# Dummy identity transposes on TensorE between router logits, ranking, list building and gate transposes

A Trainium2 kernel in raw Bass, reviewed for correctness before it was run.

## The reference

~~~python
import math
import jax, jax.numpy as jnp
from jax import lax
import numpy as np
D_MODEL = 1024
BATCH = 1
SEQ = 512
DEPTH = 1
CHUNK = 64
MIX_WIDTH = D_MODEL
ATTN_WIDTH = MIX_WIDTH // 2
ATTN_HEAD_DIM = 64
ATTN_HEADS = ATTN_WIDTH // ATTN_HEAD_DIM
ATTN_KV_HEADS = max(1, ATTN_HEADS // 4)
ATTN_GROUP = ATTN_HEADS // ATTN_KV_HEADS
WINDOW = 128
WIN_CHUNKS = WINDOW // CHUNK
DN_WIDTH = MIX_WIDTH - ATTN_WIDTH
DN_HEAD_DIM = 128
DN_HEADS = DN_WIDTH // DN_HEAD_DIM
DN_CONV_WIDTH = 4
N_EXPERTS = 32
TOP_K = 4
D_FF = D_MODEL
SWIGLU_LIMIT = 7.0
SWIGLU_ALPHA = 1.702
MOE_BLOCK = 128
NORM_EPS = 1e-6
IN_SIZES = (ATTN_HEADS * ATTN_HEAD_DIM, ATTN_KV_HEADS * ATTN_HEAD_DIM, ATTN_KV_HEADS * ATTN_HEAD_DIM,
            DN_WIDTH, DN_WIDTH, DN_WIDTH, DN_WIDTH, DN_HEADS, DN_HEADS)
IN_WIDTH = sum(IN_SIZES)
IN_SPLITS = tuple(int(s) for s in np.cumsum(IN_SIZES)[:-1])
kernel_name = "hybrid_swa_sink_gdn_moe_block"
def rms_norm(x, w):
    xf = x.astype(jnp.float32)
    y = xf * lax.rsqrt(jnp.mean(xf * xf, axis=-1, keepdims=True) + NORM_EPS)
    return (y * w.astype(jnp.float32)).astype(x.dtype)
def l2_norm(x):
    return x * lax.rsqrt(jnp.sum(x * x, axis=-1, keepdims=True) + NORM_EPS)
def swa_sink_attention(q, k, v, sinks):
    Bsz, S = q.shape[0], q.shape[1]
    nc = S // CHUNK
    qc = q.reshape(Bsz, nc, CHUNK, ATTN_KV_HEADS, ATTN_GROUP, ATTN_HEAD_DIM)
    kc = k.reshape(Bsz, nc, CHUNK, ATTN_KV_HEADS, ATTN_HEAD_DIM)
    vc = v.reshape(Bsz, nc, CHUNK, ATTN_KV_HEADS, ATTN_HEAD_DIM)
    def band(t):
        parts = [jnp.pad(t, ((0, 0), (j, 0), (0, 0), (0, 0), (0, 0)))[:, :nc]
                 for j in range(WIN_CHUNKS - 1, -1, -1)]
        return jnp.concatenate(parts, axis=2)
    kb, vb = band(kc), band(vc)
    shift = jnp.repeat(jnp.arange(WIN_CHUNKS - 1, -1, -1), CHUNK)
    valid = jnp.arange(nc)[:, None] >= shift[None, :]
    s = jnp.einsum('bnqhgd,bnkhd->bnhgqk', qc, kb).astype(jnp.float32) * (ATTN_HEAD_DIM ** -0.5)
    s = jnp.where(valid[None, :, None, None, None, :], s, -jnp.inf)
    sink = jnp.broadcast_to(
        sinks.astype(jnp.float32).reshape(ATTN_KV_HEADS, ATTN_GROUP)[None, None, :, :, None, None],
        s.shape[:-1] + (1,))
    p = jax.nn.softmax(jnp.concatenate([s, sink], axis=-1), axis=-1)[..., :-1]
    o = jnp.einsum('bnhgqk,bnkhd->bnqhgd', p.astype(v.dtype), vb)
    return o.reshape(Bsz, S, ATTN_HEADS * ATTN_HEAD_DIM)
def causal_depthwise_conv(x, w):
    return lax.conv_general_dilated(
        x, w[:, None, :].astype(x.dtype), window_strides=(1,),
        padding=[(DN_CONV_WIDTH - 1, 0)], dimension_numbers=('NWC', 'WIO', 'NWC'),
        feature_group_count=x.shape[-1])
def chunked_gated_delta_rule(q, k, v, g, beta):
    Bsz, S, H, Dk = q.shape
    Dv = v.shape[-1]
    nc = S // CHUNK
    def chunks(t):
        return jnp.moveaxis(t.reshape((Bsz, nc, CHUNK, H) + t.shape[3:]), 3, 1)
    q = chunks(q) * (Dk ** -0.5)
    k = chunks(k)
    v = chunks(v)
    beta = chunks(beta)
    g = jnp.cumsum(chunks(g), axis=-1)
    tri = jnp.tril(jnp.ones((CHUNK, CHUNK), dtype=bool))
    tri_strict = jnp.tril(jnp.ones((CHUNK, CHUNK), dtype=bool), -1)
    decay = jnp.exp(jnp.where(tri, g[..., :, None] - g[..., None, :], -jnp.inf))
    k_beta = k * beta[..., None]
    lower = jnp.where(tri_strict, jnp.einsum('bhncd,bhnsd->bhncs', k_beta, k) * decay, 0.0)
    eye = jnp.eye(CHUNK, dtype=jnp.float32)
    rhs = jnp.concatenate([v * beta[..., None], k_beta * jnp.exp(g)[..., None]], axis=-1)
    sol = lax.linalg.triangular_solve(lower + eye, rhs, left_side=True, lower=True,
                                      unit_diagonal=True)
    u, w = sol[..., :Dv], sol[..., Dv:]
    intra = jnp.where(tri, jnp.einsum('bhncd,bhnsd->bhncs', q, k) * decay, 0.0)
    q_decayed = q * jnp.exp(g)[..., None]
    g_last = g[..., -1]
    k_to_end = k * jnp.exp(g_last[..., None] - g)[..., None]
    def step(state, xs):
        q_c, k_c, u_c, w_c, intra_c, gl_c = xs
        v_new = u_c - jnp.einsum('bhck,bhkv->bhcv', w_c, state)
        o_c = (jnp.einsum('bhck,bhkv->bhcv', q_c, state)
               + jnp.einsum('bhcs,bhsv->bhcv', intra_c, v_new))
        state = state * jnp.exp(gl_c)[..., None, None] + jnp.einsum('bhck,bhcv->bhkv', k_c, v_new)
        return state, o_c
    xs = tuple(jnp.moveaxis(t, 2, 0) for t in (q_decayed, k_to_end, u, w, intra, g_last))
    state0 = jnp.zeros((Bsz, H, Dk, Dv), jnp.float32)
    _, o = lax.scan(step, state0, xs)
    return jnp.transpose(o, (1, 0, 3, 2, 4)).reshape(Bsz, S, H, Dv)
def gated_deltanet(dq, dk, dv, dz, db, da, conv_w, a_log, dt_bias, out_norm_w):
    Bsz, S = dq.shape[0], dq.shape[1]
    qkv = jax.nn.silu(causal_depthwise_conv(jnp.concatenate([dq, dk, dv], axis=-1), conv_w))
    q, k, v = jnp.split(qkv.astype(jnp.float32), 3, axis=-1)
    hs = (Bsz, S, DN_HEADS, DN_HEAD_DIM)
    q = l2_norm(q.reshape(hs))
    k = l2_norm(k.reshape(hs))
    v = v.reshape(hs)
    beta = jax.nn.sigmoid(db.astype(jnp.float32))
    g = -jnp.exp(a_log.astype(jnp.float32)) * jax.nn.softplus(
        da.astype(jnp.float32) + dt_bias.astype(jnp.float32))
    o = chunked_gated_delta_rule(q, k, v, g, beta)
    o = rms_norm(o, out_norm_w) * jax.nn.silu(dz.astype(jnp.float32).reshape(hs))
    return o.reshape(Bsz, S, DN_WIDTH).astype(dq.dtype)
def clamped_swiglu_expert(xb, w_gu, b_gu, w_down, b_down):
    gu = xb @ w_gu + b_gu
    gate = jnp.minimum(gu[:, :D_FF], SWIGLU_LIMIT)
    up = jnp.clip(gu[:, D_FF:], -SWIGLU_LIMIT, SWIGLU_LIMIT)
    act = (up + 1.0) * (gate * jax.nn.sigmoid(gate * SWIGLU_ALPHA))
    return act @ w_down + b_down
def moe_ffn(h, router_w, router_b, w_gu, b_gu, w_down, b_down):
    Bsz, S, D = h.shape
    T = Bsz * S
    P = T * TOP_K
    ht = h.reshape(T, D)
    logits = (ht @ router_w).astype(jnp.float32) + router_b.astype(jnp.float32)
    top_val, top_idx = lax.top_k(logits, TOP_K)
    gates = jax.nn.softmax(top_val, axis=-1)
    pair_expert = top_idx.reshape(P).astype(jnp.int32)
    pair_token = jnp.arange(P, dtype=jnp.int32) // TOP_K
    pair_gate = gates.reshape(P)
    order = jnp.argsort(pair_expert)
    sorted_expert = pair_expert[order]
    counts = jnp.bincount(pair_expert, length=N_EXPERTS)
    padded = (counts + MOE_BLOCK - 1) // MOE_BLOCK * MOE_BLOCK
    start = jnp.cumsum(counts) - counts
    pstart = jnp.cumsum(padded) - padded
    dest = pstart[sorted_expert] + jnp.arange(P, dtype=jnp.int32) - start[sorted_expert]
    n_rows = P + N_EXPERTS * MOE_BLOCK
    n_blocks = n_rows // MOE_BLOCK
    row_token = jnp.zeros((n_rows,), jnp.int32).at[dest].set(pair_token[order])
    row_gate = jnp.zeros((n_rows,), jnp.float32).at[dest].set(pair_gate[order])
    block_expert = jnp.minimum(
        jnp.searchsorted(jnp.cumsum(padded), jnp.arange(n_blocks) * MOE_BLOCK, side='right'),
        N_EXPERTS - 1).astype(jnp.int32)
    xb = ht[row_token].reshape(n_blocks, MOE_BLOCK, D)
    def run_block(args):
        xb_i, e = args
        return clamped_swiglu_expert(xb_i, w_gu[e], b_gu[e], w_down[e], b_down[e])
    yb = lax.map(run_block, (xb, block_expert)).reshape(n_rows, D)
    y = jnp.zeros((T, D), jnp.float32).at[row_token].add(yb.astype(jnp.float32) * row_gate[:, None])
    return y.reshape(Bsz, S, D).astype(h.dtype)
def setup_inputs(seed: int = 0) -> dict:
    key = jax.random.key(seed)
    ks = jax.random.split(key, 18)
    f32 = jnp.float32
    L = DEPTH
    nrm = lambda k, s: jax.random.normal(k, s, f32)
    x = nrm(ks[0], (BATCH, SEQ, D_MODEL))
    norm_mix_w = 1.0 + 0.02 * nrm(ks[1], (L, D_MODEL))
    w_in = nrm(ks[2], (L, D_MODEL, IN_WIDTH)) * D_MODEL ** -0.5
    attn_q_norm_w = 1.0 + 0.02 * nrm(ks[3], (L, ATTN_HEAD_DIM))
    attn_k_norm_w = 1.0 + 0.02 * nrm(ks[4], (L, ATTN_HEAD_DIM))
    attn_sinks = 0.5 * nrm(ks[5], (L, ATTN_HEADS))
    dn_conv_w = nrm(ks[6], (L, DN_CONV_WIDTH, 3 * DN_WIDTH)) * DN_CONV_WIDTH ** -0.5
    dn_a_log = jnp.log(jax.random.uniform(ks[7], (L, DN_HEADS), f32, 1.0, 16.0))
    dt = jnp.exp(jax.random.uniform(ks[8], (L, DN_HEADS), f32, math.log(1e-3), math.log(1e-1)))
    dn_dt_bias = dt + jnp.log(-jnp.expm1(-dt))
    dn_out_norm_w = 1.0 + 0.02 * nrm(ks[9], (L, DN_HEAD_DIM))
    w_out = nrm(ks[10], (L, MIX_WIDTH, D_MODEL)) * MIX_WIDTH ** -0.5
    norm_ffn_w = 1.0 + 0.02 * nrm(ks[11], (L, D_MODEL))
    router_w = nrm(ks[12], (L, D_MODEL, N_EXPERTS)) * D_MODEL ** -0.5
    router_b = 0.01 * nrm(ks[13], (L, N_EXPERTS))
    expert_w_gate_up = nrm(ks[14], (L, N_EXPERTS, D_MODEL, 2 * D_FF)) * D_MODEL ** -0.5
    expert_b_gate_up = 0.01 * nrm(ks[15], (L, N_EXPERTS, 2 * D_FF))
    expert_w_down = nrm(ks[16], (L, N_EXPERTS, D_FF, D_MODEL)) * D_FF ** -0.5
    expert_b_down = 0.01 * nrm(ks[17], (L, N_EXPERTS, D_MODEL))
    return {"x": x, "norm_mix_w": norm_mix_w, "w_in": w_in, "attn_q_norm_w": attn_q_norm_w,
            "attn_k_norm_w": attn_k_norm_w, "attn_sinks": attn_sinks, "dn_conv_w": dn_conv_w,
            "dn_a_log": dn_a_log, "dn_dt_bias": dn_dt_bias, "dn_out_norm_w": dn_out_norm_w,
            "w_out": w_out, "norm_ffn_w": norm_ffn_w, "router_w": router_w, "router_b": router_b,
            "expert_w_gate_up": expert_w_gate_up, "expert_b_gate_up": expert_b_gate_up,
            "expert_w_down": expert_w_down, "expert_b_down": expert_b_down}
def reference(x, norm_mix_w, w_in, attn_q_norm_w, attn_k_norm_w, attn_sinks, dn_conv_w,
              dn_a_log, dn_dt_bias, dn_out_norm_w, w_out, norm_ffn_w, router_w, router_b,
              expert_w_gate_up, expert_b_gate_up, expert_w_down, expert_b_down):
    Bsz, S, _ = x.shape
    h = x
    for l in range(DEPTH):
        u = rms_norm(h, norm_mix_w[l])
        proj = u @ w_in[l]
        aq, ak, av, dq, dk, dv, dz, db, da = jnp.split(proj, IN_SPLITS, axis=-1)
        aq = rms_norm(aq.reshape(Bsz, S, ATTN_HEADS, ATTN_HEAD_DIM), attn_q_norm_w[l])
        ak = rms_norm(ak.reshape(Bsz, S, ATTN_KV_HEADS, ATTN_HEAD_DIM), attn_k_norm_w[l])
        av = av.reshape(Bsz, S, ATTN_KV_HEADS, ATTN_HEAD_DIM)
        attn_out = swa_sink_attention(aq, ak, av, attn_sinks[l])
        dn_out = gated_deltanet(dq, dk, dv, dz, db, da, dn_conv_w[l], dn_a_log[l],
                                dn_dt_bias[l], dn_out_norm_w[l])
        h = h + jnp.concatenate([attn_out, dn_out], axis=-1) @ w_out[l]
        h = h + moe_ffn(rms_norm(h, norm_ffn_w[l]), router_w[l], router_b[l],
                        expert_w_gate_up[l], expert_b_gate_up[l],
                        expert_w_down[l], expert_b_down[l])
    return h
_drawn_inputs = setup_inputs
def setup_inputs(seed=0):
    import zlib
    import numpy as np
    out = dict(_drawn_inputs(seed))
    spreads = {}
    factors = {'attn_q_norm_w': 5.147,
     'attn_k_norm_w': 6.252,
     'attn_sinks': 8.0,
     'expert_b_gate_up': 8.0,
     'expert_b_down': 8.0,
     'dn_out_norm_w': 2.697,
     'router_b': 3.101}
    for name, (base, spread) in spreads.items():
        noise = np.random.default_rng([zlib.crc32(name.encode()), seed]).standard_normal(out[name].shape)
        drawn = base * np.exp(spread * noise) if base else spread * noise
        out[name] = __import__('jax').numpy.asarray(drawn.astype(out[name].dtype))
    for name, factor in factors.items():
        out[name] = (out[name] * factor).astype(out[name].dtype)
    return out
~~~

## The kernel before

This version passed the check below.

Parts that the change does not touch are left out, as marked.

~~~python
from contextlib import ExitStack
import numpy as np
import concourse.bass as bass
from concourse import mybir
from concourse.alu_op_type import AluOpType as ALU
ACT = mybir.ActivationFunctionType
AX = mybir.AxisListType
F32 = mybir.dt.float32
I32 = mybir.dt.int32
U32 = mybir.dt.uint32
P = 128
D = 1024
S = 512
NT = S // P
KD = D // P
HA, DH, KV = 8, 64, 2
HP = HA // KV
CH = 64
NCH = S // CH
HD = 4
NE, TOPK = 32, 4
EPS = 1e-6
BT = 32
MAXB = S * TOPK // BT + NE
QW = 256
ROWS = S * 4
PAD_ROW = ROWS
NC = QW // 32
LIMIT, ALPHA = 7.0, 1.702
SLABS = [(0, 256), (256, 256), (512, 256), (2304, 260), (2564, 260)] + [(768 + 256 * i, 256) for i in range(6)]
SLABW = 260
NSL = 3
TOKU = 5 * NT
CHU = 12
LEVELS = [2, 4, 8, 16, 32, 64]
def hybrid_block(nc, x, norm_mix_w, w_in, qn_w, kn_w, sinks, conv_w, a_log, dt_bias, out_norm_w, w_out,
                 norm_ffn_w, router_w, router_b, w_gu, b_gu, w_dn, b_dn, out):
    ctx = ExitStack()
    with ctx:
        def sb(name, cols, dt=F32):
            return ctx.enter_context(nc.sbuf_tensor(name, [P, cols], dt))
        sems = {}
        def S_(name):
            if name not in sems:
                sems[name] = ctx.enter_context(nc.semaphore(name))
            return sems[name]
        acc_d = out.rearrange("t (j n) -> (t j) n", j=4)
        hn_d = nc.dram_tensor("hn_scratch", (ROWS, QW), F32).ap()
        WE = [sb("W0", 24576), sb("W1", 24576)]
        W0, W1 = WE
        GUW = [w[:, 0:16384].rearrange("p (k n) -> p k n", k=KD) for w in WE]
        DNW = [w[:, 16384:24576].rearrange("p (k n) -> p k n", k=KD) for w in WE]
        ident = sb("ident", P)
        XG = sb("XG", QW)
        XT = sb("XT", 2 * P)
        GU = sb("GU", 2 * QW)
        SIG = sb("SIG", QW)
        AT = sb("AT", 2 * P)
        Y = sb("Y", QW)
        BGU = [sb("BGU0", 2 * QW), sb("BGU1", 2 * QW)]
        BDN = [sb("BDN0", QW), sb("BDN1", QW)]
        IDX = sb("IDX", MAXB + 1, U32)
        IDXC = sb("IDXC", 2, U32)
        IDXS = sb("IDXS", 1, U32)
        LASTB = sb("LASTB", NE + 1, I32)
        GATE = sb("GATE", 4 * TOPK)
        SM = sb("SM", 416)
        def small(at, n):
            return SM[:, at:at + n]
        SSX, RSX = small(0, 4), small(4, 4)
        SSA, RNA = small(8, 40), small(48, 40)
        MXS, MNEG, ESK, DEN, RDEN = [small(88 + 4 * i, 4) for i in range(5)]
        SKT = small(108, 4)
        KWT = small(112, 64)
        AL, DTB = small(176, 4), small(180, 4)
        GV, SPT, SPM = small(184, 16), small(200, 16), small(216, 16)
        BETA = small(232, 16)
        GC, GLC = small(248, 16), small(264, 16)
        NGC = small(200, 16)
        EG, EGD, EGL = small(280, 16), small(296, 16), small(312, 16)
        SSQ, RSQ = small(328, 32), small(360, 32)
        SSO, RSO = small(392, 16), small(392, 16)
        SSH, RSH = small(408, 4), small(412, 4)
        FWT = small(112, KD)
        X = W0[:, 0:4096].rearrange("p (t n) -> p t n", t=NT)
        CV = [W0[:, 512 * i:512 * i + 512] for i in range(2)]
        SG = [W0[:, 1024 + 512 * i:1536 + 512 * i] for i in range(2)]
        ST = [W0[:, 2048 + 512 * i:2560 + 512 * i] for i in range(2)]
        SGZ = [W0[:, 3072:3584], W0[:, 3584:4096]]
        UT = W0[:, 4096:8192].rearrange("p (k n) -> p k n", k=KD)
        SL = [W0[:, 8192 + i * KD * SLABW:8192 + (i + 1) * KD * SLABW].rearrange("p (k n) -> p k n", k=KD) for i in range(NSL)]
        AQ = W0[:, 14432:17504].rearrange("p (t n) -> p t n", t=NT)
        QNT = W0[:, 17504:19552].rearrange("p (c h q) -> p c h q", c=NCH, h=HP)
        KNT = W0[:, 19552:20064]
        AVS = W0[:, 20064:20448].rearrange("p (i n) -> p i n", i=3)
        MSK = [W0[:, 20480 + P * i:20608 + P * i] for i in range(7)]
        TRIU = W0[:, 21376:21504]
        ONES = W0[:, 21504:21632]
        NEGM = W0[:, 21632:21760]
        STATE = W0[:, 21760:22272]
        WO1 = W0[:, 16384:20480].rearrange("p (k n) -> p k n", k=4)
        QTM, KTM, VTM = [W1[:, 2048 * i:2048 * i + 2048].rearrange("p (t h n) -> p t h n", t=NT, h=HD)
                         for i in range(3)]
        OB = W1[:, 4096:6144].rearrange("p (t n) -> p t n", t=NT)
        WO0 = W1[:, 0:4096].rearrange("p (k n) -> p k n", k=4)
        DZ = W1[:, 6144:8224].rearrange("p (t n) -> p t n", t=NT)
        CAT = W1[:, 20480:24576].rearrange("p (k n) -> p k n", k=KD)
# ... lines 108 to 114 left out
        B = [{n: slot(i, c) for i, n in enumerate(names)} for c in range(NT)]
        for b in B:
            b.update(INT=b["KH"], CT=b["KB"], P1=b["QN"], USOL=b["QE"], U=b["KHT"], T=b["KBT"], WT=b["QNT"], VN=b["DEC"])
        STATES = [STATE, B[0]["T"]]
        QNB = [W1[:, 8224 + 640 * i:8864 + 640 * i] for i in range(2)]
        PB = [W1[:, 9504 + 512 * i:10016 + 512 * i] for i in range(2)]
        PT = W1[:, 10528:11040]
        SQA = W1[:, 11040:11680]
        NW = W1[:, 11680:12704]
        CWR = W1[0:48, 12704:12832]
        CW = W0[:, 23808:23856]
        ZNW = W0[:, 23856:23984]
        SQD = SGZ
        HNT = [W1[:, 4096 + D * i:4096 + D * i + D].rearrange("p (k n) -> p k n", k=KD) for i in range(2)]
        HN = [W1[:, 6144 + D * i:6144 + D * i + D] for i in range(2)]
        H = [W1[:, at:at + D] for at in (9216, 10240, 11264, 8192)]
        FW = W0[:, 22272:23296]
        RW = W0[:, 23296:23552].rearrange("p (k n) -> p k n", k=KD)
        RB = W0[:, 23552:23584]
        LG = W0[:, 23584:23712].rearrange("p (t n) -> p t n", t=NT)
        MX8 = W0[:, 23712:23744].rearrange("p (t n) -> p t n", t=NT)
        MI8 = W0[:, 23744:23776].bitcast(U32).rearrange("p (t n) -> p t n", t=NT)
        MIF = W0[:, 23776:23808].rearrange("p (t n) -> p t n", t=NT)
        RT = W0[:, 20480:22272]
        OH = RT[:, 0:512].rearrange("p (t k e) -> p t k e", t=NT, k=TOPK)
        MASK = RT[:, 512:640].rearrange("p (t e) -> p t e", t=NT)
        IO32 = RT[:, 640:672]
        IOB = RT[:, 800:800 + MAXB + 1]
        ONE32 = RT[:, 900:932]
        STRU = RT[:, 932:1060]
        ONER = RT[:, 1060:1188]
        TOKM = RT[:, 1188:1192]
        PJ, PM4 = RT[:, 1192:1193], RT[:, 1193:1194]
        PJI, PMI = RT[:, 1194:1195].bitcast(I32), RT[:, 1195:1196].bitcast(I32)
        LPAD = RT[:, 1428:1428 + MAXB + 1]
        RK, TPOS, BLK = [RT[:, 1196 + 16 * i:1212 + 16 * i] for i in range(3)]
        RKI = RT[:, 1276:1292].bitcast(I32)
        NBF, BEF, BSF = [RT[:, 1292 + 32 * i:1324 + 32 * i] for i in range(3)]
        NBI = RT[:, 1388:1420].bitcast(I32)
        GSUM, GREC = RT[:, 1420:1424], RT[:, 1424:1428]
        MSUM = RT[:, 1556:1620].rearrange("p (t e) -> p t e", t=2)
        BASE = RT[:, 1620:1748].rearrange("p (t e) -> p t e", t=NT)
        LISTS = W1[:, 20480:24576]
        OHB = LISTS[:, 0:512].rearrange("p (t k e) -> p t k e", t=NT, k=TOPK)
# ... lines 159 to 161 left out
        GATEB = ident[:, 0:MAXB + 1]
        XGV = XG[:, :].rearrange("p (f c) -> p c f", c=NC)
        XTV = XT[:, :].rearrange("p (c f) -> p c f", c=NC)
        ACTV = GU[:, 0:QW].rearrange("p (f c) -> p c f", c=NC)
        ATV = AT[:, :].rearrange("p (c f) -> p c f", c=NC)
        PS = [ctx.enter_context(nc.psum_tensor(f"PS{i}", [P, 512], F32))[:, :] for i in range(4)]
        PSC = ctx.enter_context(nc.psum_tensor("PSC", [P, 2, 512], F32))
        PS += [PSC[:, 0, :], PSC[:, 1, :]]
        PS += [ctx.enter_context(nc.psum_tensor(f"PS{i}", [P, 512], F32))[:, :] for i in (6, 7)]
        PA = PS[0:2]
        TA, TB, AO, XP = PS[2], PS[3], PS[6], PS[7]
        RANKS = PS[6][:, 0:NT * NE].rearrange("p (t e) -> p t e", t=NT)
        COUNT = PS[7][:, 0:NE]
        LISTP, GATEP = PS[3][:, 0:MAXB + 1], PS[2][:, 0:MAXB + 1]
        LGP = [PS[5][:, 0:NE], PS[4][:, 0:NE]]
        GPS, DPS, RPS = PS[0], PS[1][:, 0:QW], PS[6][:, 0:P]
# ... lines 178 to 193 left out
        NORM_AT = {6: (0,), 7: (1,), 8: (2,), 9: (3, 4), 10: (5, 6, 7)}
        EARLY = 11
# ... lines 196 to 295 left out
        def _(g):
            g.memset(XG[:, :], 0.0).then_inc(S_("xg_zeroed"), 1)
            g.memset(ident[:, :], 0.0).then_inc(S_("p_a"), 1)
            g.memset(ONES, 1.0).then_inc(S_("ones"), 1)
            for b in BGU + BDN:
# ... lines 301 to 303 left out
            g.wait_ge(S_("p_a"), 3)
            g.affine_select(out=ident[:, :], in_=ident[:, :], compare_op=ALU.not_equal, fill=1.0, base=0,
                            pattern=[[-1, P]], channel_multiplier=1).then_inc(S_("ident"), 1)
            g.affine_select(out=TRIU, in_=TRIU, compare_op=ALU.is_ge, fill=0.0, base=0,
                            pattern=[[1, P]], channel_multiplier=-1).then_inc(S_("tri"), 1)
            g.affine_select(out=NEGM, in_=NEGM, compare_op=ALU.is_ge, fill=-1e30, base=0,
                            pattern=[[1, P]], channel_multiplier=-1).then_inc(S_("tri"), 1)
            for i, s in enumerate([1] + LEVELS):
# ... lines 312 to 315 left out
                g.wait_ge(S_("p_b"), 4 * i + 2)
                g.affine_select(out=odd, in_=odd, compare_op=ALU.is_ge, fill=0.0, base=0,
                                pattern=[[-2 * s, P // (2 * s)], [0, s]], channel_multiplier=1).then_inc(S_("p_b"), 1)
                g.wait_ge(S_("p_b"), 4 * i + 3)
                g.affine_select(out=odd, in_=odd, compare_op=ALU.is_ge, fill=0.0, base=s - 1,
                                pattern=[[2 * s, P // (2 * s)], [0, s]], channel_multiplier=-1).then_inc(S_("p_b"), 1)
            g.wait_ge(S_("att_out"), NCH)
# ... lines 323 to 353 left out
            g.wait_ge(S_("consts"), 7)
            g.affine_select(out=STRU, in_=STRU, compare_op=ALU.is_gt, fill=0.0, base=0,
                            pattern=[[1, P]], channel_multiplier=-1).then_inc(S_("consts"), 1)
            g.wait_ge(S_("mask"), 2)
# ... lines 358 to 598 left out
        def _(pe):
            def mm(o, l, r, st, sp_):
                return pe.matmul(o, l, r, start=st, stop=sp_)
            pe.wait_ge(S_("ident"), 1)
            def u_transposes(t):
                pe.wait_ge(S_("u_ready"), t + 1)
                for half in range(2):
# ... lines 606 to 608 left out
                    for j in range(4):
                        k = 4 * half + j
                        last = pe.transpose(PS[2 + half][:, j * P:(j + 1) * P], X[:, t, k * P:(k + 1) * P], ident[:, :])
                    last.then_inc(S_("ut_ps"), 1)
            def bank_free(n):
# ... lines 614 to 620 left out
            def tok_unit(n):
# ... lines 622 to 631 left out
                if t == NT - 1:
                    pe.transpose(TB[:, 0:P], ident[:, :], ident[:, :]).then_inc(S_("slab_used"), 1)
            u_transposes(0)
            for n in range(TOKU):
# ... lines 636 to 646 left out
            pe.wait_ge(S_("par_in"), 16 * 8)
            pe.transpose(XP[:, 0:48], CWR, ident[0:48, 0:48]).then_inc(S_("cw_ps"), 1)
            conv_unit(0)
            def qk_transposes(t):
# ... lines 651 to 654 left out
                for h in range(4):
                    pe.transpose(TA[:, h * P:(h + 1) * P], q[:, h * P:(h + 1) * P], ident[:, :])
                pe.transpose(TB[:, 0:P], q[:, 512:640], ident[:, :]).then_inc(S_("qk_ps"), 1)
            qk_transposes(0)
            qk_transposes(1)
            pe.wait_ge(S_("kt_ready"), 2)
            pe.wait_ge(S_("avs_in"), 16 * 6)
            def headwise(bank, sem, l, r):
# ... lines 663 to 665 left out
                last.then_inc(S_(sem), 1)
            def dt(c, i, n, ready, count):
                m = 4 * c + i
                pe.wait_ge(S_(ready), count)
                if m >= 2:
                    pe.wait_ge(S_("dt_ready"), m - 1)
                for h in range(HD):
                    last = pe.transpose(PS[4 + m % 2][:, h * P:(h + 1) * P], B[c][n][:, h * P:(h + 1) * P], ident[:, :])
                last.then_inc(S_("dt_ps"), 1)
            def li(c):
# ... lines 676 to 692 left out
            for i in range(CHU + 2):
                if i < CHU:
                    if i:
                        conv_unit(i)
                    if i % 2:
                        pe.transpose(TB[:, 0:P], ident[:, :], ident[:, :]).then_inc(S_("slab_used"), 1)
                if 2 <= i < NCH + 2:
                    n = i - 2
# ... lines 701 to 730 left out
                if 1 <= i <= NCH:
# ... lines 732 to 738 left out
                    for g in range(4):
                        last = pe.transpose(TA[0:k, g * P:(g + 1) * P], PB[n % 2][:, g * P:g * P + k], ident[:, :])
                    last.then_inc(S_("pt_ps"), 1)
                if 2 <= i:
# ... lines 743 to 748 left out
                    for t in range(NT):
                        last = pe.transpose(XP[:, t * P:(t + 1) * P], ST[u % 2][:, t * P:(t + 1) * P], ident[:, :])
                    last.then_inc(S_("st_ps"), 1)
                if i == EARLY + 1:
                    pe.wait_ge(S_("att_out"), NCH)
                    prepare(0)
                if i == EARLY + 2:
                    prepare(1)
            for c in range(2, NT):
                prepare(c)
            li(NT - 1)
            def t0(c):
                pe.wait_ge(S_("u_init"), c + 1)
                if c >= 2:
                    pe.wait_ge(S_("t_ready"), c - 1)
                for h in range(HD):
                    hs = slice(h * P, (h + 1) * P)
                    last = pe.transpose(PS[c % 2][:, hs], B[c]["U"][:, hs], ident[:, :])
                last.then_inc(S_("t0_ps"), 1)
            t0(0)
            t0(1)
            pe.wait_ge(S_("dt_ready"), 4 * NT)
            pe.wait_ge(S_("dsub"), NT)
            STEPS = len(LEVELS) * NT
            def corners(lv):
                return [(b, b + 32, 32) for b in (0, 64)] if lv == 4 else [(0, 64, 64)]
            for m in range(STEPS + 1):
                if m < STEPS:
                    b, lv, bank = B[m % NT], m // NT, PS[4 + m % 2]
                    if m >= NT:
                        pe.wait_ge(S_("t_upd"), m - NT + 1)
                    else:
                        pe.wait_ge(S_("t_ready"), m + 1)
                    if lv < 4:
                        pe.wait_ge(S_("ct"), m + 1)
                        for h in range(HD):
                            last = mm(compact(bank, lv)[:, h], b["CT"][:, h * P:(h + 1) * P], even(b["T"], lv)[:, h], True, True)
                    else:
                        for h in range(HD):
                            for at, to, s in corners(lv):
                                last = pe.matmul(bank[to:to + s, h * s:h * s + s], b["LT"][at:at + s, h * P + to:h * P + to + s],
                                                 b["T"][at:at + s, h * P + at:h * P + at + s], start=True, stop=True,
                                                 tile_position=(at, to), skip_group_check=True)
                    last.then_inc(S_("p1_ps"), 1)
                if m >= 1:
                    n = m - 1
                    b, lv, bank = B[n % NT], n // NT, PS[6 - 6 * (n % 2)]
                    pe.wait_ge(S_("p1_ready"), n + 1)
                    if n >= NT:
                        pe.wait_ge(S_("u_upd"), n - NT + 1)
                    if n == 1:
                        pe.wait_ge(S_("t_ready"), 3)
                    if n >= 2:
                        if n - 2 < 5 * NT:
                            pe.wait_ge(S_("t_upd"), n - 1)
                        else:
                            pe.wait_ge(S_("u_upd"), n - 1)
                    if lv < 4:
                        for h in range(HD):
                            last = mm(bank[:, h * 64:h * 64 + 64], b["U"][:, h * P:(h + 1) * P], b["P1"][:, h * 64:h * 64 + 64], True, True)
                    elif lv == 4:
                        for h in range(HD):
                            for at, to, s in corners(lv):
                                last = pe.matmul(bank[to:to + s, h * s:h * s + s], b["U"][to:to + s, h * P + to:h * P + to + s],
                                                 b["P1"][to:to + s, h * s:h * s + s], start=True, stop=True,
                                                 tile_position=(to, to), skip_group_check=True)
                    else:
                        for h in range(HD):
                            last = pe.matmul(bank[0:64, h * 64:h * 64 + 64], b["P1"][64:P, h * 64:h * 64 + 64],
                                             b["U"][64:P, h * P + 64:h * P + P], start=True, stop=True,
                                             tile_position=(64, 0), skip_group_check=True)
                    last.then_inc(S_("p2_ps"), 1)
                if m < 2:
                    t0(m + 2)
            def uw(c):
                pe.wait_ge(S_("u_upd"), (len(LEVELS) - 1) * NT + c + 1)
                pe.wait_ge(S_("uw") if c else S_("li"), 2 * c if c else 2 * NT)
                pe.wait_ge(S_("vb_ready"), c + 1)
                headwise(PS[2], "uw_ps", B[c]["U"], B[c]["VB"])
                headwise(PS[3], "uw_ps", B[c]["KBEG"], B[c]["U"])
            def dcat(c):
                pe.wait_ge(S_("dn_out"), c + 1)
                if c >= 2:
                    pe.wait_ge(S_("dcat"), c - 1)
                for h in range(HD):
                    last = pe.transpose(PS[2 + c % 2][:, h * P:(h + 1) * P], OB[:, c, h * P:(h + 1) * P], ident[:, :])
                last.then_inc(S_("dcat_ps"), 1)
            early = [(half, k) for half in range(2) for k in range(4)]
            def early_outproj(count):
                for _ in range(count):
                    half, k = early.pop(0)
                    mm(PS[half], CAT[:, k, 0:P], WO0[:, k, half * 512:half * 512 + 512], k == 0, False)
            pe.wait_ge(S_("wo_in"), 16 * 3)
            uw(0)
            uw(1)
            pe.wait_ge(S_("u_upd"), len(LEVELS) * NT)
            for c in range(NT):
                b, state = B[c], STATES[c % 2]
                if c:
                    pe.wait_ge(S_("uw"), 2 * c + 2)
                    pe.wait_ge(S_("state"), c)
                    headwise(PS[7], "ws_ps", b["WT"], state)
                early_outproj(2 if c == 0 else 1)
                pe.wait_ge(S_("vnew"), c + 1)
                if c < NT - 1:
                    headwise(PS[5], "kv_ps", b["KTE"], b["VN"])
                if c >= 2:
                    pe.wait_ge(S_("o_evac"), c - 1)
                for h in range(HD):
                    hs = slice(h * P, (h + 1) * P)
                    o = PS[6 - 2 * (c % 2)][:, hs]
                    if c:
                        mm(o, b["QET"][:, hs], state[:, hs], True, False)
                    last = mm(o, b["INT"][:, hs], b["VN"][:, hs], c == 0, True)
                last.then_inc(S_("o_ps"), 1)
                if c + 2 < NT:
                    uw(c + 2)
            early_outproj(len(early))
            pe.wait_ge(S_("uw"), 2 * NT)
            dcat(0)
            def h_transposes(t):
                pe.wait_ge(S_("h_add"), 2 * t + 2)
                pe.wait_ge(S_("dcat"), NT)
                for half in range(2):
                    if t:
                        pe.wait_ge(S_("ht_ready"), 2 * t - 1 + half)
                    for j in range(4):
                        k = 4 * half + j
                        last = pe.transpose(PS[2 + half][:, j * P:(j + 1) * P], H[t][:, k * P:(k + 1) * P], ident[:, :])
                    last.then_inc(S_("ht_ps"), 1)
            def logits(t):
                pe.wait_ge(S_("ht_ready"), 2 * t + 2)
                if t >= 2:
                    pe.wait_ge(S_("logits"), t - 1)
                for k in range(KD):
                    last = mm(LGP[t % 2], HNT[t % 2][:, k, :], RW[:, k, :], k == 0, k == KD - 1)
                last.then_inc(S_("lg_ps"), 1)
            for n in range(2 * NT):
                t, half = n // 2, n % 2
                if half == 0:
                    pe.wait_ge(S_("dcat"), t + 1)
                if n >= 2:
                    pe.wait_ge(S_("h_add"), n - 1)
                for k in range(0 if t else 4, KD):
                    w = WO0[:, k, :] if k < 4 else WO1[:, k - 4, :]
                    last = mm(PS[n % 2], CAT[:, k, t * P:(t + 1) * P], w[:, half * 512:half * 512 + 512], k == 0, k == KD - 1)
                last.then_inc(S_("outproj"), 1)
                if n < NT - 1:
                    dcat(n + 1)
                if n in (3, 4, 6):
                    h_transposes(n // 2 - 1)
                if n == 4:
                    pe.wait_ge(S_("rw_scaled"), 1)
                    logits(0)
                if n == 5:
                    logits(1)
            logits(2)
            h_transposes(3)
            logits(3)
            pe.wait_ge(S_("consts"), 8)
            pe.wait_ge(S_("msum"), 2)
            mm(COUNT, ONER, MSUM[:, 1, :], True, False)
            mm(RANKS[:, 0, :], STRU, MASK[:, 0, :], True, True)
            mm(RANKS[:, 1, :], ONER, MASK[:, 0, :], True, False)
            mm(RANKS[:, 1, :], STRU, MASK[:, 1, :], False, True)
            mm(RANKS[:, 2, :], ONER, MSUM[:, 0, :], True, False)
            mm(RANKS[:, 2, :], STRU, MASK[:, 2, :], False, True)
            mm(RANKS[:, 3, :], ONER, MSUM[:, 1, :], True, False)
            pe.wait_ge(S_("mask"), NT)
            mm(COUNT, ONER, MASK[:, 3, :], False, True).then_inc(S_("count_ps"), 1)
            mm(RANKS[:, 3, :], STRU, MASK[:, 3, :], False, True).then_inc(S_("rank_ps"), 1)
            for t in range(NT):
                pe.wait_ge(S_("t1_ready"), t + 1)
                pe.wait_ge(S_("b1_ready"), t + 1)
                for k in range(TOPK):
                    last = mm(PS[4][0:MAXB + 1, 0:BT], B1[:, t, k, :], T1[:, t, k, :], t == 0 and k == 0, t == NT - 1 and k == TOPK - 1)
            last.then_inc(S_("list_ps"), 1)
            pe.transpose(RPS, ident[:, :], ident[:, :]).then_inc(S_("d_ps"), 1)
            pe.wait_ge(S_("rows4"), 1)
            pe.transpose(LISTP, L4, ident[0:MAXB + 1, 0:MAXB + 1]).then_inc(S_("list_t"), 1)
            pe.wait_ge(S_("tg_ready"), 1)
            for i in range(4 * TOPK):
                t, k = i // TOPK, i % TOPK
                last = mm(PS[5][0:MAXB + 1, 0:BT], B1[:, t, k, :], TG[:, t, k, :], i == 0, i == 4 * TOPK - 1)
            last.then_inc(S_("gate_ps"), 1)
            pe.wait_ge(S_("rows4"), 2)
            pe.transpose(GATEP, G4, ident[0:MAXB + 1, 0:MAXB + 1]).then_inc(S_("gl_ps"), 1)
            def gate_up(i, p, rnd, first_of_expert, first):
                pe.wait_ge(S_("xt_ready"), i + 1)
                if not first:
                    pe.wait_ge(S_("gu_evac"), i)
                for k in range(KD):
                    if first_of_expert and k % 2 == 0:
                        pe.wait_ge(S_(f"gu_in{p}{k // 2}"), rnd)
                    for j in range(4):
                        rhs = GUW[p][:, k, :].rearrange("p (g n) -> p g n", g=2)[:, :, j * QW:(j + 1) * QW]
                        last = pe.matmul(GPS[32 * j:32 * j + 32, :].rearrange("p (g n) -> p g n", g=2),
                                         XT[:, 32 * k:32 * k + 32], rhs,
                                         start=(k == 0), stop=(k == KD - 1), tile_position=(0, 32 * j), skip_group_check=True)
                    if k % 2:
                        last.then_inc(S_(f"gu_read{k // 2}" if k < KD - 1 else "gu_ps"), 1)
            def down(i, p, rnd):
                pe.wait_ge(S_("at_ready"), i + 1)
                pe.wait_ge(S_("y_ready"), i + 1)
                if rnd is not None:
                    pe.wait_ge(S_(f"dn_in{p}0"), rnd)
                    pe.wait_ge(S_(f"dn_in{p}1"), rnd)
                for k in range(KD):
                    for j in range(4):
                        last = pe.matmul(DPS[32 * j:32 * j + 32, :],
                                         AT[:, 32 * k:32 * k + 32],
                                         DNW[p][:, k, j * QW:(j + 1) * QW],
                                         start=(k == 0), stop=(k == KD - 1), tile_position=(0, 32 * j), skip_group_check=True)
                    if k == KD // 2 - 1:
                        last.then_inc(S_("dn_read"), 1)
                last.then_inc(S_("d_ps"), 1)
            def more_blocks(e, p, before, rnd):
                last = pe.value_load(LASTB[0:1, bass.ds(e, 1)], min_val=0, max_val=MAXB - 1)
                with pe.If(last > before + 1):
                    with pe.Fori(before + 2, last + 1) as i:
                        gate_up(i, p, rnd, False, False)
                        down(i - 1, p, rnd)
                return last
            def expert(e, p, before, rnd, prnd):
                gate_up(before + 1, p, rnd, True, False)
                down(before, 1 - p, prnd)
                return more_blocks(e, p, before, rnd)
            gate_up(0, 0, 16, True, True)
            last = pe.value_load(LASTB[0:1, 0:1], min_val=0, max_val=MAXB - 1)
            with pe.If(last > 0):
                gate_up(1, 0, 16, False, False)
                down(0, 0, 16)
            with pe.If(last > 1):
                with pe.Fori(2, last + 1) as i:
                    gate_up(i, 0, 16, False, False)
                    down(i - 1, 0, 16)
            with pe.Fori(0, NE // 2 - 1) as r:
                last = pe.value_load(LASTB[0:1, bass.ds(2 * r, 1)], min_val=0, max_val=MAXB - 1)
                last = expert(2 * r + 1, 1, last, (r + 1) * 16, (r + 1) * 16)
                expert(2 * r + 2, 0, last, (r + 2) * 16, (r + 1) * 16)
            last = pe.value_load(LASTB[0:1, NE - 2:NE - 1], min_val=0, max_val=MAXB - 1)
            last = expert(NE - 1, 1, last, NE * 8, NE * 8)
            down(last, 1, NE * 8)
        @block.vector
        def _(v):
            stt, tt, ts = v.scalar_tensor_tensor, v.tensor_tensor, v.tensor_scalar
            chain = [0]
            def link(ins):
                chain[0] += 1
                ins.then_inc(S_("v_chain"), 1)
                v.wait_ge(S_("v_chain"), chain[0])
            v.wait_ge(S_("nw_in"), 16)
            for t in range(NT):
                r = RSX[:, t:t + 1]
                v.wait_ge(S_("ssx"), t + 1)
                ts(SSX[:, t:t + 1], SSX[:, t:t + 1], 1.0 / D, EPS, ALU.mult, ALU.add).then_inc(S_("meansq"), 1)
                v.wait_ge(S_("sqrt"), t + 1)
                link(v.reciprocal(r, r))
                stt(out=X[:, t, :], in0=X[:, t, :], scalar=RSX[:, t:t + 1], in1=NW, op0=ALU.mult, op1=ALU.mult).then_inc(S_("u_ready"), 1)
            v.wait_ge(S_("par_in"), 16 * 8)
            link(stt(out=KWT, in0=KWT, scalar=DH ** -0.5, in1=SIG[:, 0:64], op0=ALU.mult, op1=ALU.mult))
            for t in range(NT):
                v.wait_ge(S_("tok_evac"), 2 * NT + t + 1)
                link(tt(SQA, AQ[:, t, 0:640], AQ[:, t, 0:640], ALU.mult))
                link(v.tensor_reduce(SSA[:, 10 * t:10 * t + 10], SQA.rearrange("p (h n) -> p h n", h=10), AX.X, ALU.add))
            ts(SSA, SSA, 1.0 / DH, EPS, ALU.mult, ALU.add).then_inc(S_("meansq"), 1)
            v.wait_ge(S_("sqrt"), NT + 1)
            link(v.reciprocal(RNA, RNA))
            def qk_normed(t):
                if t >= 2:
                    v.wait_ge(S_("qk_ps"), t - 1)
                q = QNB[t % 2]
                tt(q[:, 0:512].rearrange("p (h g d) -> p g h d", h=4, g=2),
                   AQ[:, t, 0:512].rearrange("p (g h d) -> p g h d", g=2, h=4),
                   RNA[:, 10 * t:10 * t + 8].rearrange("p (g h o) -> p g h o", g=2, o=1).to_broadcast([P, 2, 4, 64]), ALU.mult).then_inc(S_("qkn"), 1)
                k = q[:, 512:640].rearrange("p (g d) -> p g d", g=2)
                tt(k, AQ[:, t, 512:640].rearrange("p (g d) -> p g d", g=2), bc(RNA[:, 10 * t + 8:10 * t + 10], 64), ALU.mult).then_inc(S_("qkn"), 1)
                v.wait_ge(S_("qkn"), 3 * t + 2)
                tt(k, k, bm(KWT, 2), ALU.mult).then_inc(S_("qkn"), 1)
            qk_normed(0)
            qk_normed(1)
            for t in range(NT):
                v.wait_ge(S_("z_sig"), t + 1)
                tt(DZ[:, t, 0:512], DZ[:, t, 0:512], SGZ[t % 2], ALU.mult).then_inc(S_("z_done"), 1)
            v.wait_ge(S_("z_done"), NT)
            for t in range(NT):
                tt(h4(DZ[:, t, 0:512]), h4(DZ[:, t, 0:512]), bm(ZNW, HD), ALU.mult).then_inc(S_("zw"), 1)
            link(tt(SPT.rearrange("p (t h) -> p t h", t=NT), DZ[:, :, 516:520], bm(DTB, NT), ALU.add))
            link(ts(SPM, SPT, -1.0, None, ALU.mult))
            tt(SPM, SPM, SPT, ALU.min).then_inc(S_("dn_vec"), 1)
            v.wait_ge(S_("dn_vec"), 1)
            link(ts(SPT, SPT, 0.0, None, ALU.max))
            v.wait_ge(S_("dn_act"), 2)
            ts(SPM, SPM, 1.0, None, ALU.add).then_inc(S_("dn_vec"), 1)
            v.wait_ge(S_("dn_act"), 4)
            link(tt(SPT, SPT, SPM, ALU.add))
            v.wait_ge(S_("dn_act"), 3)
            link(ts(AL, AL, -1.0, None, ALU.mult))
            tt(GV.rearrange("p (t h) -> p t h", t=NT), SPT.rearrange("p (t h) -> p t h", t=NT), bm(AL, NT), ALU.mult).then_inc(S_("dn_vec"), 1)
            v.wait_ge(S_("cw_ps"), 1)
            v.tensor_copy(CW, XP[:, 0:48]).then_inc(S_("cw_evac"), 1)
            v.wait_ge(S_("cw_evac"), 1)
            qk_normed(2)
            qk_normed(3)
            def taps(i):
                n = TOKU + i
                v.wait_ge(S_("proj_ps"), n + 1)
                if i >= 2:
                    v.wait_ge(S_("sig"), i - 1)
                    v.wait_ge(S_("silu"), i - 1)
                src, cv = PA[n % 2], CV[i % 2]
                ts(cv, src, CW[:, 36 + i:37 + i], None, ALU.mult).then_inc(S_("conv"), 1)
                for j in range(1, 4):
                    v.wait_ge(S_("conv"), 4 * i + j)
                    col = (3 - j) * 12 + i
                    stt(out=cv[:, j:S], in0=src[:, 0:S - j], scalar=CW[:, col:col + 1], in1=cv[:, j:S],
                        op0=ALU.mult, op1=ALU.add).then_inc(S_("conv"), 1)
            def silu(i):
                v.wait_ge(S_("sig"), i + 1)
                if i >= 2:
                    v.wait_ge(S_("st_ps"), i - 1)
                tt(ST[i % 2], CV[i % 2], SG[i % 2], ALU.mult).then_inc(S_("silu"), 1)
            def softmax_a(n):
                w = P if n else CH
                v.wait_ge(S_("sc_ps"), n + 1)
                if n >= 2:
                    v.wait_ge(S_("pt_ps"), n - 1)
                if n:
                    v.wait_ge(S_("shifted"), n)
                sc = PSC[:, :, 0:256].rearrange("p k (h n) -> p k h n", h=2)[:, :, :, 0:w]
                link(v.tensor_reduce(MXS.rearrange("p (k h) -> p k h", k=2), sc, AX.X, ALU.max))
                link(tt(MXS, MXS, SKT, ALU.max))
                link(tt(MNEG, SKT, MXS, ALU.subtract))
                pb = PB[n % 2].rearrange("p (k h n) -> p k h n", k=2, h=2)[:, :, :, 0:w]
                tt(pb, sc, MXS.rearrange("p (k h o) -> p k h o", k=2, o=1).to_broadcast([P, 2, 2, w]), ALU.subtract).then_inc(S_("shifted"), 1)
            def softmax_b(n):
# ... lines 1085 to 1100 left out
            def decayed(c):
# ... lines 1102 to 1109 left out
                link(tt(h4(b["CT"]), h4(b["LT"]), bm(MSK[0], HD), ALU.mult))
                tt(h4(b["U"]), bm(ident[:, :], HD), h4(b["CT"]), ALU.subtract).then_inc(S_("u_init"), 1)
            for i in range(CHU + 1):
                if i < CHU:
# ... lines 1114 to 1340 left out
_INS = ["x", "norm_mix_w", "w_in", "attn_q_norm_w", "attn_k_norm_w", "attn_sinks", "dn_conv_w", "dn_a_log", "dn_dt_bias",
        "dn_out_norm_w", "w_out", "norm_ffn_w", "router_w", "router_b", "expert_w_gate_up", "expert_b_gate_up",
        "expert_w_down", "expert_b_down"]
def kernel(**inputs):
# ... lines 1345 to 1350 left out
    for name in _INS:
        a = _np.ascontiguousarray(inputs[name])[0]
        arrays[f"in_{name}"] = a
        args.append(nc.dram_tensor(f"in_{name}", a.shape, _mybir.dt.from_np(a.dtype), kind="ExternalInput").ap())
    out = nc.dram_tensor("out_0", (S, D), _mybir.dt.float32, kind="ExternalOutput").ap()
# ... lines 1356 to 1359 left out
~~~

## The change

The tail of the mixing phase leaves TensorE waiting on Vector and Scalar work: the residual adds, the evacuation of the transposed hidden states, the top-k masks and the list and gate tables. The new helper `fill(count)` issues throwaway transposes of the identity into a scratch slice of PSUM, `PS[1][:, 0:P]`. This is meant to keep the array active in those gaps, so that its clock does not fall to the idle rate before the expert matmuls start. The results are never read and no semaphore is touched.

~~~diff
--- before.py
+++ after.py
@@ -901,11 +901,17 @@
                     pe.wait_ge(S_("rw_scaled"), 1)
                     logits(0)
                 if n == 5:
                     logits(1)
+            def fill(count):
+                for _ in range(count):
+                    pe.transpose(PS[1][:, 0:P], ident[:, :], ident[:, :])
             logits(2)
+            fill(3)
             h_transposes(3)
+            fill(4)
             logits(3)
+            fill(6)
             pe.wait_ge(S_("consts"), 8)
             pe.wait_ge(S_("msum"), 2)
             mm(COUNT, ONER, MSUM[:, 1, :], True, False)
             mm(RANKS[:, 0, :], STRU, MASK[:, 0, :], True, True)
@@ -916,8 +922,9 @@
             mm(RANKS[:, 3, :], ONER, MSUM[:, 1, :], True, False)
             pe.wait_ge(S_("mask"), NT)
             mm(COUNT, ONER, MASK[:, 3, :], False, True).then_inc(S_("count_ps"), 1)
             mm(RANKS[:, 3, :], STRU, MASK[:, 3, :], False, True).then_inc(S_("rank_ps"), 1)
+            fill(16)
             for t in range(NT):
                 pe.wait_ge(S_("t1_ready"), t + 1)
                 pe.wait_ge(S_("b1_ready"), t + 1)
                 for k in range(TOPK):
@@ -930,8 +937,9 @@
             for i in range(4 * TOPK):
                 t, k = i // TOPK, i % TOPK
                 last = mm(PS[5][0:MAXB + 1, 0:BT], B1[:, t, k, :], TG[:, t, k, :], i == 0, i == 4 * TOPK - 1)
             last.then_inc(S_("gate_ps"), 1)
+            fill(14)
             pe.wait_ge(S_("rows4"), 2)
             pe.transpose(GATEP, G4, ident[0:MAXB + 1, 0:MAXB + 1]).then_inc(S_("gl_ps"), 1)
             def gate_up(i, p, rnd, first_of_expert, first):
                 pe.wait_ge(S_("xt_ready"), i + 1)
~~~

## The check

The check is the build for the chip, then a run in the instruction-level simulator with its race detector on. The run must end, and the outputs must be finite and agree with the reference within bounds. The ways it can end:

A. it passes
B. a data race: two accesses to the same memory (SBUF, PSUM or DRAM) that nothing orders, a PSUM bank conflict among them
C. a semaphore race: a wait that different increments can meet, or an increment or clear that is not ordered with a wait and can change what the wait sees
D. deadlock or hang: instructions wait on each other for ever, whether the build finds the cycle, the simulator stops, or the run times out
E. NaN or inf turns up in an output or on the way
F. wrong values: finite, but they differ from the reference by more than the check allows
G. a read of memory that was never written or still holds another tile's data, or an access out of bounds
H. the build refuses the kernel: no space, an operand or instruction that the hardware rules do not allow, or a check of the builder such as low-precision accumulation
I. the chip stops the program with an error

## The review, before the run

The change adds only TensorE instructions. Each reads `ident` and writes `PS[1][:, 0:P]`, with no wait and no increment. What matters is who else uses bank PS[1] and `ident` at the five call sites.

**PS[1] at `fill(3)`: least trusted.**
- The output projection writes `PS[n % 2]`. Its guard `if n >= 2: pe.wait_ge(S_("h_add"), n - 1)` shows that residual add n is the reader of that bank.
- The last trip is n = 7. It writes all 512 columns of PS[1] and raises `outproj` to 8. Residual add 7 then reads PS[1] and raises `h_add` to 8.
- The old code next touched PS[1] in `down`, far later. Between them came `h_transposes(3)`, which waits for `h_add` at 2*3+2 = 8.
- `fill(3)` stands before that wait. Among the waits TensorE has passed by then are these:
  - n = 7 waited for `h_add` 6, which covers adds 0 to 5.
  - `h_transposes(2)` also waited for `h_add` 6.
  - `logits(2)` waited for `ht_ready` 6 and `logits` 1.
- None of these names add 7. `ht_ready` 6 is the copy of tile 2's transposes, issued before outproj 7, so it can finish before add 7 starts. `logits` 1 is the evacuation of tile 0's logits, issued back at n = 4.
- Either semaphore could cover add 7 only if its engine's hidden program placed add 7, or a wait that covers it, before that increment. Both inputs are ready a whole projection earlier, so that order would be unnatural.
- The timing agrees. After outproj 7, TensorE has eight 32-column matmuls in `logits(2)` and then the fills. The add must read 512 fp32 columns from PSUM, about (120+512)/0.96 ≈ 660 ns by the VectorE cost table, if Vector does it. The gap being filled is largely the wait for that add.
- The fill therefore overwrites columns 0 to 127 of a bank that may still be being read. The Trainium skill's PSUM page also makes a TensorE write against another engine's read in one bank and quadrant a collision, even at disjoint columns. If the write wins, H[3] columns 512 to 639 get identity values.

**Later fills against residual adds.** `fill(4)`, `fill(6)`, `fill(16)` and `fill(14)` all follow `h_transposes(3)`, hence `h_add` 8. They are safe from add 7.

**PS[1] at `fill(14)` against the block loop.**
- A dummy `d_ps` increment comes earlier, from the `RPS` transpose, and `down(0)` waits for `y_ready` 1. A dummy evacuation of `DPS` therefore probably exists.
- If it comes after `GATEB`, which is made from `GATEP`, it is behind `gl_ps`. That increment follows `fill(14)` on TensorE, which completes in order. It is probably ordered, though the reader is hidden.

**PS[1] against `down`.** Fills and `down` share one in-order engine, and each `down` group starts with `start=(k == 0)`. Leftover identity data does not enter a sum.

**`ident`.** `GATEB = ident[:, 0:MAXB + 1]` overwrites it, but the old `GATEP` transpose already reads `ident` after the last fill. Any legal overwrite waits for `gl_ps`, so the fills add no new hazard.

**Other banks.** Logits use PS[5] and PS[4], ranks PS[6], counts PS[7], lists PS[4] and PS[3], and gates PS[5] and PS[2]. The fills touch none of them. The COUNT and RANKS accumulation groups are not interrupted in their banks.

**Semaphores and deadlock.** No count changes, and the fills wait on nothing.

**Build.** A 128×128 fp32 transpose into a PSUM slice has the same form as `pe.transpose(TB[:, 0:P], ident[:, :], ident[:, :])`. The n = 7 group was closed with stop.

**Numerics.** Fill results are never meant to be read. Wrong values could come only through the overlap with add 7, and the race detector should report that first.

Chances: A 0.13, B 0.80, C 0.01, D 0.01, E 0.01, F 0.02, G 0.01, H 0.01, I 0.00.

Forecast: B.

## The result

The version failed with a data race.

~~~text
PsumBankConflict: PSUM bank conflict (core 0): DVE READ(PS1) and the earlier PE WRITE(PS1) both use PSUM bank 1, partitions 0-31, and nothing orders them: the earlier instruction is PE instruction #1017 and engine DVE is only synchronized with PE instructions through #1006. Two engines may not access one 2048-byte PSUM bank within the same 32-partition quadrant at the same time, reads included and whether or not their bytes overlap (here partitions 0-127 on PE and 0-127 on DVE): the bank is one single-ported RAM per partition and the hardware does not arbitrate. On trn2 the NEFF runs to completion and NRT reports TRAINIUM_NC_ERROR_TYPE_PSUM_COLLISION (NRT_EXEC_COMPLETED_WITH_ERR, code 1004), a colliding read can return corrupted data and a colliding Activation or DVE write is mostly dropped; measured for every pairing of a PE write, an Activation read or write and a DVE read or write in one block, clean across quadrants and across banks. Order the two with a semaphore wait, or put them on different banks. (neuron-cc's scheduler fences such pairs, in a pass concourse does not run; Tile serializes the accesses to each PSUM bank.)
Prior Instruction I-2477 :  PE Matmult out=[dt.float32@PS1_set:[[512, 128], [1, 128]]] in=[dt.float32@ident_set:[[128, 128], [1, 128]], dt.float32@ident_set:[[128, 128], [1, 128]]] start_tensor_calc=True stop_tensor_calc=True is_transpose=True tile_size=(128, 128) tile_position=(0, 0) 
Current Instruction I-4154 : DVE TensorTensor wait:S[outproj]>=8 out=[dt.float32@W1_set+8704:[[24576, 128], [1, 512]]] in=[dt.float32@W1_set+8704:[[24576, 128], [1, 512]], dt.float32@PS1_set:[[512, 128], [1, 512]]] op=AluOpType.add  update:S[h_add]++1
~~~

## The repair

A later version passed the same check. Against the failing version:

~~~diff
--- before.py
+++ after.py
@@ -900,19 +900,18 @@
                 if n == 4:
                     pe.wait_ge(S_("rw_scaled"), 1)
                     logits(0)
                 if n == 5:
                     logits(1)
             def fill(count):
                 for _ in range(count):
                     pe.transpose(PS[1][:, 0:P], ident[:, :], ident[:, :])
             logits(2)
-            fill(3)
             h_transposes(3)
             fill(4)
             logits(3)
             fill(6)
             pe.wait_ge(S_("consts"), 8)
             pe.wait_ge(S_("msum"), 2)
             mm(COUNT, ONER, MSUM[:, 1, :], True, False)
             mm(RANKS[:, 0, :], STRU, MASK[:, 0, :], True, True)
             mm(RANKS[:, 1, :], ONER, MASK[:, 0, :], True, False)
~~~

## Why

The fault is the position of `fill(3)`. The helper writes `PS[1][:, 0:P]` and waits for nothing. At that call, bank PS[1] still holds the last output projection, which a Vector add has yet to read.

**Which add it is.** The output projection writes `PS[n % 2]`, so n = 7 writes PS[1]. Its last matmul raises `outproj` to 8. The tool's current instruction is a DVE add with `wait:S[outproj]>=8`, an input of PS1 columns 0 to 511 and `update:S[h_add]++1`. It writes W1 from column 8704. H[3] starts at column 8192 of W1, so this is the second half of tile 3: residual add 7, the reader of trip n = 7.

**What the two engines know of each other.**
- The add waits for the projection, but nothing tells it about PE work issued after that. The tool puts the DVE's knowledge of PE at #1006 and the conflicting write at #1017.
- After the last projection matmul, `logits(2)` issues 8 matmuls (KD = 8) and `fill(3)` issues 3 transposes. If only matmuls and transposes are numbered and #1006 is that last matmul, then 1006 + 8 + 3 = 1017 is the third fill; if the two waits of `logits(2)` are numbered as well, 1017 is the first fill. The distance fits, but the printed message does not state the numbering rule.
- In the other direction, the highest `h_add` value TensorE has waited for is 6: trip n = 7 waits for n - 1 = 6, and `h_transposes(2)` waits for 2*2 + 2 = 6. These cover adds 0 to 5. In `logits(2)`, the waits for `ht_ready` 6 and `logits` 1 do not order add 7 either, since the detector still found the pair unordered.
- The first wait that covers add 7 is `pe.wait_ge(S_("h_add"), 2 * t + 2)` in `h_transposes(3)`, with value 8. It stands immediately after `fill(3)`.

In the simulated run the fill was the earlier instruction and the add came later. The detector therefore reported an unordered pair in bank 1 of PSUM. Before the change, TensorE issued nothing into PS[1] between projection 7 and that wait.

**The repair.** It deletes the single line `fill(3)` and changes nothing else. TensorE's next write to PS[1] is then `fill(4)`, which follows the `h_add` wait of 8 in program order on the same engine. The unordered pair is gone, so this is a cure and does not merely silence the checker.

The helper, `fill(4)`, `fill(6)`, `fill(16)` and `fill(14)` all remain, and that version passed. They were not part of the fault. This also closes the question of `fill(14)` against the later users of PS[1] and `ident`, as far as that run goes.

A `pe.wait_ge(S_("h_add"), 8)` before `fill(3)` would order it too (not run), but those fills would then start only after the add and would no longer fill the wait for it.

**Not settled.** The message does not show whether the two accesses overlapped in time or the write had finished before the read began. It does not show what values the add took in. No timing is shown, so whether the remaining fills help is unknown.

## On a chip

It could do harm on a chip as well. If the fill lands before the add reads, the code makes the add take identity values in place of the projection in 128 columns; if the two overlap, the Trainium skill's PSUM page says the hardware does not arbitrate, raises PSUM_COLLISION (status 1004) and mostly gives the reader wrong data. Which of these happens, or whether the add finishes before the fill and no harm is done, depends on timing that nothing above shows.

## The review in hindsight

The review forecast B and named the right call, bank and reader. The deciding step was listing the waits TensorE had passed before `fill(3)` and finding that "None of these name add 7", then setting that against the `h_add` wait of 8 one line later. The tool's add, with `outproj` at 8 and output at W1 column 8704, is exactly the residual add 7 it described. Its tentative timing clause, "if Vector does it", was borne out: the reader is the DVE.

One detail was loose. The review says that H[3] columns 512 to 639 "get identity values". The tool shows an in-place add into W1, so those columns would get the residual plus the identity. That changes nothing in the verdict.

Its caution over `fill(14)` was placed properly as "probably ordered", and the repaired version, which keeps that call, passed.

## What to carry to other kernels

An instruction whose result is never read still writes its bank. When adding dummy work on TensorE, find the last reader of the target bank on another engine and check that TensorE has already waited for that reader's increment, or for a later one that covers it, with the count worked out. A reader's wait on the producer orders it after the producer, but not against later writes from the same engine. Moving such work even one line ahead of an existing wait can remove the only ordering it had.
